# A change to a kernel

A Trainium2 kernel in raw Bass. Each change is traced through the code before it is run; then its result is given, and at the end why.

## The inputs

From the reference program:

~~~python
D_MODEL = 1024
BATCH = 1
SEQ = 256
DEPTH = 2
EXPAND = 2
WIDTH = EXPAND * D_MODEL
HEAD_DIM = 128
A_HEADS = WIDTH // HEAD_DIM
B_HEADS = WIDTH // HEAD_DIM
N_A = DEPTH // 2
N_B = DEPTH - N_A
CHUNK = 64
Q_BLOCK = 128
EPS = 1e-6
HEAD_DIM_2 = 64
A_HEADS_2 = 8
A_KV_HEADS = 2
A_WIDTH = A_HEADS_2 * HEAD_DIM_2
A_KV_WIDTH = A_KV_HEADS * HEAD_DIM_2
IDX_HEADS = 4
IDX_DIM = 64
IDX_SCALE = (IDX_HEADS * IDX_DIM) ** -0.5
TOPK_MAX = 256
POOL_WINDOWS = (2, 4, 8, 16)
POOL_GROUP = 128
POOL_WIDTH = POOL_GROUP * len(POOL_WINDOWS)
EVEN_MIX_WIDTH = A_WIDTH + POOL_WIDTH
EVEN_IN_COLS = A_WIDTH + 2 * A_KV_WIDTH + IDX_HEADS * IDX_DIM + IDX_DIM + IDX_HEADS + POOL_WIDTH
C_HEADS = 16
C_WIDTH = C_HEADS * HEAD_DIM_2
D_FF = -(-8 * D_MODEL // (3 * 256)) * 256
N_EVEN = (DEPTH + 1) // 2
N_ODD = DEPTH // 2
_drawn_inputs = setup_inputs
def setup_inputs(seed=0):
    out = dict(first_inputs(seed))
    for name, value in second_inputs(seed + 1).items():
        if name != "x":
            out[name + "_2"] = value
    return out
def setup_inputs(seed=0):
    import zlib
    import numpy as np
    out = dict(_drawn_inputs(seed))
    spreads = {}
    factors = {'norm_g': 4.352,
     'a_onorm_g': 6.526,
     'kv_mod_b': 7.15,
     'kv_norm_g': 8.0,
     'kv_fb': 3.01,
     'k_norm_g': 8.0,
     'b_q_norm_g': 8.0,
     'ev_q_norm_g_2': 5.831,
     'ev_k_norm_g_2': 8.0,
     'norm_ffn_g_2': 5.614,
     'ev_pool_scale_2': 5.528}
    for name, (base, spread) in spreads.items():
        noise = np.random.default_rng([zlib.crc32(name.encode()), seed]).standard_normal(out[name].shape)
        drawn = base * np.exp(spread * noise) if base else spread * noise
        out[name] = __import__('jax').numpy.asarray(drawn.astype(out[name].dtype))
    for name, factor in factors.items():
        out[name] = (out[name] * factor).astype(out[name].dtype)
    return out
~~~

## The kernel

This version passes the check below. Parts that the changes do not touch are left out, as marked.

~~~python
from contextlib import ExitStack
import numpy as np
import concourse.bass as bass
from concourse import mybir
from concourse.alu_op_type import AluOpType as ALU
ACT = mybir.ActivationFunctionType
F32 = mybir.dt.float32
F32R = mybir.dt.float32r
I32 = mybir.dt.int32
X = mybir.AxisListType.X
P = 128
D = 1024
T = 256
NT = T // P
KD = D // P
W = 2048
HA = W // P
# ... lines 18 to 30 left out
LOW = -3e38
# ... lines 32 to 105 left out
def build(nc, a, const, mask, out):
# ... lines 107 to 109 left out
    FIRST = {}
    for n, (s, _) in enumerate(UNITS):
        FIRST.setdefault(s, n)
    with ExitStack() as ctx:
        def sb(name, shape, dt=F32):
            return ctx.enter_context(nc.sbuf_tensor(name, shape, dt))
        def sem(name):
            return ctx.enter_context(nc.semaphore(name))
        raw = sb("raw_weights", [P, NRAW, PIECE])
        w_hi = sb("w_hi", [P, NSPLIT * PART], F32R)
        w_lo = sb("w_lo", [P, NSPLIT * PART], F32R)
        with nc.sbuf_tensor("act_f32", [P, 2, 16 * T], F32) as act_f32:
            pass
        act_hi = sb("act_hi", [P, 16, T], F32R)
        act_lo = sb("act_lo", [P, 16, T], F32R)
        f_parts = sb("f_parts", [48, T], F32R)
        f_pick = sb("f_pick", [48, HA], F32R)
        big = sb("big", [P, 5, ARRAY])
# ... lines 128 to 139 stand in the diff
        inv_count = cst[:, 1280:1344].rearrange("p (g t) -> p g t", g=4)
        def grid(n, heads=HA):
            return big[:, n, 0:heads * T].rearrange("p (h t) -> p h t", h=heads)
        xn = big[:, 4, 0:NT * D].rearrange("p (t n) -> p t n", t=NT)
        SELF, KV = 0, KD
# ... lines 145 to 161 left out
        eps_t = small[:, 110:111]
# ... lines 163 to 173 left out
        def fox_chunk(h):
            return (KD + h) % HA
        def square_bank(n):
            return ps[:, 4 if 8 <= n < 16 else 4 + n % 2, :]
# ... lines 178 to 185 left out
        c_in, ident_in, masks_in, rows_a_in, rows_b_in, x_in, gate_b_in, out_stored = (sem(n) for n in (
            "c_in", "ident_in", "masks_in", "rows_a_in", "rows_b_in", "x_in", "gate_bias_in", "out_stored"))
# ... lines 188 to 190 left out
        unit_ready = sem("unit_ready")
# ... lines 192 to 209 left out
        for n, piece in enumerate(PIECES):
# ... lines 211 to 217 left out
            elif kind == "forget":
                src = by_k(slot(n)[:, 0:KD * HA]).rearrange("p k (a n) -> p k a n", a=1)
                add_half(n, src.to_broadcast([P, KD, 8, HA]), lambda v: v.rearrange("p (k a n) -> p k a n", k=KD, a=8))
            elif kind == "ev_small":
                w = by_k(slot(n)[:, 0:KD * 68])
                src = w[:, :, 0:HD2].rearrange("p k (a n) -> p k a n", a=1)
                add_half(n, src.to_broadcast([P, KD, 2, HD2]), lambda v: v.rearrange("p (k a n) -> p k a n", k=KD, a=2))
                add_half(n, w[:, :, 64:68], lambda v: by_k(v[:, 0:KD * 4]))
            elif kind == "ev_kv":
                w = by_k(slot(n))
                for g in range(2):
                    src = w[:, :, g * HD2:(g + 1) * HD2].rearrange("p k (a n) -> p k a n", a=1)
                    add_half(n, src.to_broadcast([P, KD, 2, HD2]),
                             lambda v: v.rearrange("p (k a n) -> p k a n", k=KD, a=2))
# ... lines 232 to 251 left out
        def wait_read(eng, stage, i):
            u = FIRST[stage] + i
            eng.wait_ge(unit_free[UNITS[u][1]], before(UNITS[u][1], u))
# ... lines 255 to 269 left out
        def st(name):
            if name not in S:
                S[name] = sem(name)
            return S[name]
# ... lines 274 to 280 stand in the diff
                     "ev_mixed "
                     "ds_logits ds_max ds_exp ds_prob ds_turned ds_tcopied ds_o ds_out "
                     "up_silu g_full g_hi sb_z sb_ln sb_soft sb_masked sb_log sb_exp sb_sel sb_o sb_out"
# ... lines 284 to 290 left out
        def piece_dma(n):
# ... lines 292 to 303 left out
            if kind == "forget":
                return by_k(s[:, 0:KD * HA]), col_tile(a["kv_w"], 2 * W, HA)
            if kind == "b_in":
                return wide, col_tile(a["b_w_in"][0], T * i, T)
            if kind == "ev_small":
                return by_k(s[:, 0:KD * 68]), col_tile(a["ev_w_in_2"][0], 1024, 68)
# ... lines 310 to 325 left out
        v_rows = [act_f32[:, t, KD * T:] for t in range(NT)]
        kst_sb = work[:, 0:512].rearrange("p (b t k) -> p b t k", b=2, t=2)
        att_sb = work[:, 512:1024].rearrange("p (b t c) -> p b t c", b=2, t=2)
        state = work[:, 1024:1792].rearrange("p (b n v) -> p b n v", b=2, n=3)
        o_sq = work[:, 1792:2304].rearrange("p (b t) -> p b t", b=2)
        o_r = work[:, 2304:2816].rearrange("p (b t) -> p b t", b=2)
        o_tmp = work[:, 2816:3072]
        o_full = work[:, 3072:3584].rearrange("p (b t) -> p b t", b=2)
        h_full = work[:, 2560:3584].rearrange("p (b n) -> p b n", b=2)
# ... lines 335 to 341 stand in the diff
        prob = big[:, 4, 768:768 + 3 * S3].rearrange("p (b n) -> p b n", b=3)
        probT = work[:, 2048:2048 + 2 * S3].rearrange("p (b n) -> p b n", b=2)
        evq = big[:, 0, 0:1024].rearrange("p (c t) -> p c t", c=4)
# ... lines 345 to 362 left out
        silu_a = work[:, 0:512].rearrange("p (b t) -> p b t", b=2)
        g_full = work[:, 512:1024].rearrange("p (b t) -> p b t", b=2)
        odq, odk = grid(0, 8), big[:, 0, 2048:4096].rearrange("p (h t) -> p h t", h=8)
        odv = big[:, 1, 0:2048].rearrange("p (t n) -> p t n", t=NT)
        def sb_ln_t(i):
            return work[:, (i % 2) * S3:(i % 2) * S3 + S3]
        def sb_brk(i):
            return work[:, (2 + i % 3) * S3:(2 + i % 3) * S3 + S3]
        def sb_prob(i):
            return work[:, (5 + i % 3) * S3:(5 + i % 3) * S3 + S3]
        block = ctx.enter_context(nc.Block())
        vec_rows = [work[:, 0:P], work[:, P:2 * P]]
        c_row = work[0:KD, 2 * P:3 * P]
        ROWS_A = sum(n for _, n in VEC_A)
        def vector_rows(eng, vecs, rows, sem_):
            r = 0
            for name, n in vecs:
                src = a[name]
                if len(src.shape) == 2:
                    src = src.rearrange("a b -> (a b)")
                eng.dma_start(rows[r:r + n, :], src.rearrange("(r c) -> r c", c=P)).then_inc(sem_, 16)
# ... lines 384 to 389 stand in the diff
            vector_rows(pool, VEC_B, vec_rows[1], rows_b_in)
            r = sum(n for _, n in VEC_B)
            for i, name in enumerate(("ev_q_norm_g_2", "ev_k_norm_g_2")):
                for half in range(2):
# ... lines 394 to 400 stand in the diff
                pool.wait_ge(done, i + 1)
                pool.tensor_copy(act_hi[:, chunk, :], full).then_inc(st("out_hi"), 1)
                outs[0] += 1
                pool.wait_ge(st("out_hi"), outs[0])
                pool.tensor_tensor(act_lo[:, chunk, :], full, act_hi[:, chunk, :].bitcast(F32), ALU.subtract)\
                    .then_inc(freed, 1)
            outs = [0]
            for h in range(HA):
                split_output(h, o_full[:, h % 2, :], st("ot_ready"), st("ot_split"), h)
            pool.wait_ge(x_done, 4)
            pool.dma_start(gate[:, :], a["mod_b"][1:2, 2 * D:3 * D].to_broadcast([P, D])).then_inc(gate_b_in, 16)
            for u in range(4):
                pair = slice(2 * u, 2 * u + 2)
                wait_read(pool, "norm1", u)
                pool.tensor_copy(act_hi[:, pair, :], h_self[:, pair, :]).then_inc(self_hi, 1)
# ... lines 416 to 425 stand in the diff
            pool.wait_ge(st("fx_out"), HA)
            pool.memset(u_pad[:, :, 0:PAD], 0.0)
            pool.memset(run_a[:, 0:PAD], 0.0)
            link(pool.memset(run_b[:, 0:PAD], 0.0))
            for g in range(4):
# ... lines 431 to 438 left out
                pool.tensor_tensor(mixed[:, g, 0:PAD], src[:, PAD:2 * PAD], inv_count[:, g, :], ALU.mult)
                link(pool.tensor_scalar(mixed[:, g, PAD:], src[:, 2 * PAD:], 1.0 / step, None, ALU.mult))
                pool.tensor_tensor(mixed[:, g, :], mixed[:, g, :], u[:, PAD:], ALU.subtract).then_inc(st("ev_mixed"), 1)
            for c in range(HE // 2):
                split_output(c, o_full[:, c % 2, :], st("ds_out"), st("ds_split"), OUT2 + c)
            for i in range(HO + 3):
# ... lines 445 to 454 left out
                if i >= 4 and i % 2 == 0:
                    c = (i - 4) // 2
                    split_output(c, o_full[:, c % 2, :], st("sb_out"), st("sb_split"), OUT2 + c)
        down_half = {}
        @block.tensor
        def _(pe):
# ... lines 461 to 469 left out
            def used(s, ins=None):
                if ins is None:
                    half_use[s] = (unit_ready, unit[0])
# ... lines 473 to 484 left out
            def close_unit(ins, s):
                ins.then_inc(unit_ready, 1)
                unit_half[unit[0] - 1] = s
            def features(dst, s, base, fresh=None):
                wh, wl = by_k(half_flat(w_hi, s)), by_k(half_flat(w_lo, s))
                if fresh is not None:
                    if fresh < 2:
                        lo_sem, count = h_lo, 4 * fresh
                    else:
                        lo_sem, count = unit_free["v"], before("v", FIRST[f"norm{fresh}"]) - 1
# ... lines 495 to 501 left out
                    for k in range(KD):
                        if k % 2 == 0:
                            pe.wait_ge(lo_sem, count + k // 2 + 1)
# ... lines 505 to 520 left out
            def project_tokens(stage, kind, base):
                banks = [open_unit(stage) for _ in range(NT)]
                for piece in range(2):
# ... lines 524 to 530 left out
                    for t in range(NT):
# ... lines 532 to 539 left out
                        if piece == 1:
                            ins.then_inc(unit_ready, 1)
# ... lines 542 to 587 left out
            def norm(j):
                first = unit[0]
                banks = [open_unit(f"norm{j}") for _ in range(4)]
                for t in range(NT):
                    for k in range(KD):
# ... lines 593 to 596 left out
                        if t == NT - 1 and k % 2 == 1:
                            ins.then_inc(unit_ready, 1)
# ... lines 599 to 612 left out
            pe.wait_ge(ident_in, 16)
            pe.transpose(ps[:, 5, 0:KD], c_row, ident[0:KD, 0:KD]).then_inc(c_turned, 1)
# ... lines 615 to 679 left out
            def square_sums(h):
                pe.wait_ge(st("osq_ready"), h + 1)
                pe.matmul(ps[:, 2 + h % 2, T:2 * T], ones, o_sq[:, h % 2, :], start=True, stop=True)\
# ... lines 683 to 697 left out
                    square_sums(i - 3)
            pe.wait_ge(st("o_used"), HA)
# ... lines 700 to 723 stand in the diff
            used(s)
            pe.wait_ge(self_lo, 4)
# ... lines 726 to 745 left out
            def fox_logits(h):
                if h % 2 == 0:
                    wait_read(pe, "q", h // 2)
                if h == 0:
                    pe.wait_ge(st("nf_ready"), 1)
                    pe.wait_ge(st("hrstd_ready"), 8)
# ... lines 752 to 769 left out
            def fox_pv(h):
# ... lines 771 to 773 left out
                if h >= 1:
                    pe.wait_ge(st("fx_out"), h)
# ... lines 776 to 778 left out
                pe.matmul(bank[:, P:T], vh(0), probT[:, h % 2, P:2 * P], start=True, stop=False)
                pe.matmul(bank[:, P:T], vh(1), probT[:, h % 2, 2 * P:3 * P], start=False, stop=True)\
                    .then_inc(st("fx_o"), 1)
# ... lines 782 to 788 stand in the diff
                    fox_logits(i - 4)
                if i < HA:
                    s = next_half("b_in")
# ... lines 792 to 797 left out
                elif i < HA + 2:
# ... lines 799 to 803 left out
                    pe.wait_ge(st("fx_split"), i - HA + 1)
                    out_parts(s, fox_chunk(i - HA), [p for p in range(4) if p != spare], i == HA)
                    late.append(s)
                else:
                    if late:
                        wait_read(pe, "q", 7)
                        for k, s in enumerate(late):
                            used(s, out_parts(s, fox_chunk(k), [spare], k == 0))
                        late = []
                    pe.wait_ge(st("fx_split"), i - HA + 1)
                    out_half("b_out", fox_chunk(i - HA), False, False)
                if i >= 5:
                    fox_pv(i - 5)
            for k in range(5, HA):
                pe.wait_ge(st("fx_split"), k + 1)
                out_half("b_out", fox_chunk(k), False, k == HA - 1)
            norm(2)
            count = 16
# ... lines 822 to 826 left out
            wh, wl = (by_k(half_flat(w, s)[:, 0:KD * 4]) for w in (w_hi, w_lo))
            wait_lo(s)
            for t in range(NT):
                dst, tok = bank[:, T + 4 * t:T + 4 * t + 4], slice(t * P, (t + 1) * P)
                for k in range(KD):
                    pe.matmul(dst, act_hi[:, k, tok], wh[:, k, :], start=(k == 0), stop=False)
                    pe.matmul(dst, act_lo[:, k, tok], wh[:, k, :], start=False, stop=False)
                    ins = pe.matmul(dst, act_hi[:, k, tok], wl[:, k, :], start=False, stop=(k == KD - 1))
# ... lines 835 to 854 left out
            for t in range(NT):
                dst, tok = bank[:, t * P:(t + 1) * P], slice(t * P, (t + 1) * P)
                for k in range(KD):
                    pe.matmul(dst, act_hi[:, k, tok], wh[:, k, :], start=(k == 0), stop=False)
                    pe.matmul(dst, act_lo[:, k, tok], wh[:, k, :], start=False, stop=False)
                    ins = pe.matmul(dst, act_hi[:, k, tok], wl[:, k, :], start=False, stop=(k == KD - 1))
# ... lines 861 to 872 stand in the diff
                    wait_read(pe, "ev_q", 1)
                rows = slice(HD2 * (h % 2), HD2 * (h % 2) + HD2)
                for t in range(NT):
# ... lines 876 to 902 left out
            raw_use[n] = (unit_ready, unit[0])
            out_project("ev_out", 8, OUT2, lambda k: pe.wait_ge(st("ds_split"), k + 1) if k < 4 else
                        wait_read(pe, "ev_pool", (k - 4) // 2))
            def feed_forward(layer, xs, fresh):
                def up(i):
# ... lines 908 to 911 left out
                    for j in range(2):
                        s = next_half("w3")
                        features(banks[j][:, T:2 * T], s, SELF).then_inc(unit_ready, 1)
                        half_use[s] = (unit_ready, unit[0] - 1 + j)
# ... lines 916 to 991 left out
            norm(5)
            feed_forward(1, 20, 5)
# ... lines 994 to 1000 stand in the diff
                dst, src = piece_dma(n)
                sp.dma_start(dst, src).then_inc(loaded[n % NRAW], 16)
                if n == 2:
                    vector_rows(sp, VEC_A, vec_rows[0], rows_a_in)
                if n == 6:
                    sp.dma_start(x[:, :, :], a["x"][0].rearrange("(t p) n -> p t n", p=P)).then_inc(x_in, 16)
            for t in range(NT):
                sp.wait_ge(x_done, 4 * 5 + 2 * (t + 1))
                sp.dma_start(out[0, t * P:(t + 1) * P, :], x[:, t, :]).then_inc(out_stored, 16)
            sp.wait_ge(out_stored, 16 * NT)
        @block.scalar
        def _(act):
            def link(ins):
                then("act", act, ins)
# ... lines 1015 to 1025 left out
            def unit_of(stage, i):
                u = FIRST[stage] + i
                advance(unit_half[u] + NSPLIT - 1)
                act.wait_ge(unit_ready, u + 1)
# ... lines 1030 to 1032 left out
            def norm(j, base, scale, shift=None):
                ln_exp_tables()
                for t in range(NT):
                    for n in range(2):
# ... lines 1037 to 1042 left out
                        if n == 0:
                            link(act.activation(mean_eps, ssum[:, 0:1], ACT.Identity, scale=1.0 / D, bias=eps_t))
                    link(act.activation(rstd[:, t:t + 1], ssum[:, 1:2], ACT.Ln, scale=1.0 / D, bias=mean_eps))
                    act.activation(rstd[:, t:t + 1], rstd[:, t:t + 1], ACT.Exp, scale=-0.5).then_inc(rstd_done, 1)
                if j == 0:
                    act.wait_ge(mod_read, 4)
                for u in range(4):
                    act.wait_ge(unit_ready, FIRST[f"norm{j}"] + u + 1)
                    for k in (2 * u, 2 * u + 1):
                        ins = scaled(act_hi[:, base + k, :], j, k, scale, shift)
                    ins.then_inc(h_hi, 1)
            def scaled(dst, j, k, scale, shift):
                bank = unit_bank(FIRST[f"norm{j}"] + k // 2)
                return act.activation(dst, bank[:, (k % 2) * T:(k % 2 + 1) * T], ACT.Identity, scale=scale[:, k:k + 1],
                                      bias=0.0 if shift is None else shift[:, k:k + 1])
            act.wait_ge(c_turned, 1)
            act.activation(silu_c, ps[:, 5, 0:KD], ACT.Silu).then_inc(silu_c_ready, 1)
# ... lines 1060 to 1072 left out
            def logs(g):
                for h in range(4 * g, 4 * g + 4):
                    act.activation(fz_b[:, h, :], fz_b[:, h, :], ACT.Ln, scale=one_m_lb[:, h:h + 1],
                                   bias=lb[:, h:h + 1]).then_inc(st("ln_ready"), 1)
            def exps(g):
                sl = slice(4 * g, 4 * g + 4)
                act.wait_ge(st("scan_ready"), g + 1)
                act.activation(q_dec[:, sl, :], fz_b[:, sl, :], ACT.Exp).then_inc(st("exp_ready"), 1)
                act.activation(k_in[:, sl, :], fz_b[:, sl, :], ACT.Exp, scale=-1.0).then_inc(st("exp_ready"), 1)
                act.wait_ge(st("spread_ready"), g + 1)
                act.activation(k_st[:, sl, :], k_st[:, sl, :], ACT.Exp).then_inc(st("spread_exp"), 1)
            logs(0)
            for g in range(4):
                e = unit_half[FIRST["a_i"] + 2 * g + 1]
# ... lines 1087 to 1096 left out
            for u in range(8):
                advance(unit_half[FIRST["a_q"] + u] + NSPLIT - 1)
# ... lines 1099 to 1107 left out
            advance(unit_half[FIRST["a_g"] + 7] + NSPLIT)
            def o_scale(h):
# ... lines 1110 to 1112 left out
                link(act.activation(o_r[:, h % 2, :], ps[:, 2 + h % 2, T:2 * T], ACT.Ln,
                                    scale=1.0 / P, bias=eps_t))
                act.activation(o_r[:, h % 2, :], o_r[:, h % 2, :], ACT.Exp, scale=-0.5).then_inc(st("orstd_ready"), 1)
# ... lines 1116 to 1136 left out
            count = [0]
            normed_units = [("k", i) for i in range(8)] + [("q", i) for i in range(8)] + [
                ("ev_k", 0), ("ev_q", 0), ("ev_q", 1)]
            def square_unit(stage, i):
                n = count[0]
                bank = unit_of(stage, i)
                if n >= 2:
                    act.wait_ge(st("hssq_ready"), n - 1)
                act.activation(h_sq[:, n % 2, :], bank, ACT.Square).then_inc(st("hsq_ready"), 1)
# ... lines 1146 to 1155 stand in the diff
                    scale_unit(i - 1, P)
            for u in range(8):
                bank = unit_of("v", u)
# ... lines 1159 to 1165 left out
            link(act.activation(f_a, bank[0:HA, 0:T], ACT.Abs, bias=forget_b))
            link(act.activation(f_a, f_a, ACT.Exp, scale=-1.0))
            act.activation(f_a, f_a, ACT.Ln, bias=1.0).then_inc(st("f_ln"), 1)
# ... lines 1169 to 1172 left out
            def softmax_heads(pre, heads):
                for i in range(heads + 2):
                    if i < heads:
# ... lines 1176 to 1178 left out
                        for t, q in enumerate((Q0, Q1)):
                            c = 2 * (i % 2) + t
                            ins = act.activation(prob[:, i % 3, q], lg[:, i % 2, q], ACT.Exp,
                                                 bias=row_neg[:, c:c + 1], accum_out=row_sum[:, c:c + 1])
# ... lines 1183 to 1192 left out
            advance(unit_half[FIRST["g"] + 7] + NSPLIT - 1)
            for i in range(HA + 5):
# ... lines 1195 to 1204 left out
                if 4 <= i < HA + 4:
# ... lines 1206 to 1209 left out
                    for t, q in enumerate((Q0, Q1)):
                        c = 2 * (h % 2) + t
                        ins = act.activation(prob[:, h % 3, q], lg[:, h % 2, q], ACT.Exp,
                                             bias=row_neg[:, c:c + 1], accum_out=row_sum[:, c:c + 1])
                    ins.then_inc(st("fx_exp"), 1)
                advance(unit_half[FIRST["g"] + 7] + NSPLIT + i - (i > HA))
# ... lines 1216 to 1254 left out
            def take_queries(u):
                bank = unit_of(f"od_q{u}", 0)
                act.activation(odq[:, 2 * u:2 * u + 2, :], bank.rearrange("p (h t) -> p h t", h=2), ACT.Copy,
                               scale=float(HD2 ** -0.5)).then_inc(unit_free["a"], 1)
# ... lines 1259 to 1263 left out
            for i in range(HO + 2):
                if i >= 2:
# ... lines 1266 to 1269 left out
                    act.activation(sb_prob(h), ps[:, 4 + h % 3, 0:S3], ACT.Exp).then_inc(st("sb_exp"), 1)
                if i < HO:
# ... lines 1272 to 1276 left out
                    act.activation(sb_ln_t(i), sb_ln_t(i), ACT.Ln, bias=1.0).then_inc(st("sb_ln"), 1)
# ... lines 1278 to 1285 left out
        def _(dve):
            def link(ins):
                then("dve", dve, ins)
            split, piece_at = [0], [8]
            def advance(upto):
                while split[0] <= min(upto, len(HALVES) - 1):
# ... lines 1292 to 1300 left out
                    dve.tensor_tensor(half_view(w_lo, s), HALVES[s][2], half_view(w_hi, s).bitcast(F32),
                                      ALU.subtract).then_inc(lo_done, 1)
                    split[0] += 1
            def unit_of(stage, i):
                u = FIRST[stage] + i
                advance(unit_half[u] + NSPLIT - 1)
                dve.wait_ge(unit_ready, u + 1)
                return unit_bank(u)
            def normalize(j):
                for t in range(NT):
                    dve.wait_ge(rstd_done, 2 * j + t + 1)
                    for n in range(2):
                        sl = slice(n * HALF, (n + 1) * HALF)
                        dve.tensor_scalar(xn[:, t, sl], x[:, t, sl], rstd[:, t:t + 1], None, ALU.mult).then_inc(xn_done, 1)
            def norm(j, base, scale, shift):
                if j > 0:
                    normalize(j)
                for u in range(4):
# ... lines 1319 to 1337 left out
                    dve.tensor_tensor(act_lo[:, base + 2 * u:base + 2 * u + 2, :],
                                      h_full[:, b, :].rearrange("p (k t) -> p k t", k=2),
                                      act_hi[:, base + 2 * u:base + 2 * u + 2, :].bitcast(F32),
                                      ALU.subtract).then_inc(h_lo, 1)
# ... lines 1342 to 1377 left out
            def mod_take(m):
# ... lines 1379 to 1385 left out
                dst, c, bias, b, gain = dest[m]
                if gain is None:
                    dve.tensor_tensor(dst[:, c:c + 4], bank[:, 0:4], bias[:, b:b + 4], ALU.add).then_inc(mod_read, 1)
                else:
                    link(dve.scalar_tensor_tensor(out=mod_tmp, in0=bank[:, 0:4], scalar=1.0, in1=bias[:, b:b + 4],
                                                  op0=ALU.add, op1=ALU.add))
                    dve.tensor_tensor(dst[:, c:c + 4], mod_tmp, gain, ALU.mult).then_inc(mod_read, 1)
# ... lines 1393 to 1418 left out
            dve.wait_ge(masks_in, 32)
            def scans(g):
# ... lines 1421 to 1428 left out
                dve.tensor_tensor(dst, part[:, :, CHUNK - 1:CHUNK].to_broadcast([P, 4 * NC, CHUNK]), part,
                                  ALU.subtract).then_inc(st("spread_ready"), 1)
            def decayed_keys(g):
# ... lines 1432 to 1435 left out
                for h in range(4 * g, 4 * g + 4):
                    for k in (k_in, k_st):
                        dve.scalar_tensor_tensor(out=k[:, h, :], in0=k_in0[:, h, :], scalar=one_m_lb[:, h:h + 1],
                                                 in1=k[:, h, :], op0=ALU.mult, op1=ALU.mult)\
                            .then_inc(st("kin_ready"), 1)
            scans(0)
            for g in range(4):
                e = unit_half[FIRST["a_i"] + 2 * g + 1]
# ... lines 1444 to 1449 left out
            for u in range(8):
# ... lines 1451 to 1454 left out
                dve.tensor_tensor(q_dec[:, sl, :], bank.rearrange("p (h t) -> p h t", h=2), q_dec[:, sl, :], ALU.mult)\
                    .then_inc(unit_free["v"], 1)
            advance(unit_half[FIRST["a_g"] + 7] + NSPLIT - 1)
            mod_take(13)
            dve.wait_ge(unit_free["a"], before("a", FIRST["a_g"] + 7))
            def o_out(h):
# ... lines 1461 to 1463 left out
                dve.scalar_tensor_tensor(out=o_tmp, in0=ps[:, 2 + h % 2, 0:T], scalar=col["a_onorm_g"][:, h:h + 1],
                                         in1=o_r[:, h % 2, :], op0=ALU.mult, op1=ALU.mult).then_inc(st("o_used"), 1)
# ... lines 1466 to 1468 left out
                dve.tensor_tensor(o_full[:, h % 2, :], o_tmp, silu_g[:, h, :], ALU.mult).then_inc(st("ot_ready"), 1)
            for i in range(HA + 4):
# ... lines 1471 to 1479 left out
                if 1 <= i < HA + 1:
# ... lines 1481 to 1485 left out
                    for n in range(1, NC - 1):
                        ins = dve.scalar_tensor_tensor(out=state[:, h % 2, n, :], in0=state[:, h % 2, n - 1, :],
                                                       scalar=dl[:, h, n:n + 1], in1=ps[:, h % 2, n * P:(n + 1) * P],
                                                       op0=ALU.mult, op1=ALU.add)
# ... lines 1490 to 1495 left out
            def normed(stage, i, n, dst, gain):
                bank = unit_of(stage, i)
                if n < 7:
                    advance(unit_half[FIRST[stage] + i] + NSPLIT + 1)
                if n == 7:
# ... lines 1501 to 1507 stand in the diff
            bank = unit_of("forget", 0)
            dve.wait_ge(fb_in, 16)
            dve.tensor_scalar(f_b, bank[0:HA, 0:T], forget_b, 0.0, ALU.add, ALU.min).then_inc(st("f_min"), 1)
            dve.wait_ge(st("f_ln"), 1)
            link(dve.tensor_tensor(f_b, f_a, f_b, ALU.subtract))
# ... lines 1513 to 1518 left out
            dve.tensor_tensor(f_parts[32:48, :], neg_f, f_parts[0:HA, :].bitcast(F32), ALU.subtract)\
                .then_inc(st("nf_ready"), 1)
            mod_take(15)
            last_g = unit_half[FIRST["g"] + 7]
            for u in range(8):
                advance(unit_half[FIRST["g"] + u] + NSPLIT - 1)
            dve.wait_ge(unit_free["a"], before("a", FIRST["g"] + 7))
            def softmax_heads(pre, heads, bias, output):
                for i in range(heads + 4):
                    if i < heads:
# ... lines 1529 to 1532 left out
                        for t, q in enumerate((Q0, Q1)):
                            ins = dve.tensor_tensor_reduce(out=lg[:, i % 2, q], in0=ps[:, 4 + i % 2, q], in1=bias[:, q],
                                                           scale=1.0, scalar=LOW, op0=ALU.add, op1=ALU.max,
                                                           accum_out=row_max[:, c + t:c + t + 1])
                        link(ins)
                        dve.tensor_scalar(row_neg[:, c:c + 2], row_max[:, c:c + 2], -1.0, None, ALU.mult)\
                            .then_inc(st(pre + "_max"), 1)
                    if 1 <= i < heads + 1:
# ... lines 1541 to 1544 left out
                        for t, q in enumerate((Q0, Q1)):
                            ins = dve.tensor_scalar(prob[:, h % 3, q], prob[:, h % 3, q], row_inv[:, c + t:c + t + 1],
                                                    None, ALU.mult)
# ... lines 1548 to 1550 left out
            def fox_out(h):
                dve.wait_ge(st("fx_o"), h + 1)
                if h >= 2:
                    dve.wait_ge(st("fx_split"), h - 1)
                dve.tensor_tensor(o_full[:, h % 2, :], ps[:, 7, 0:T], silu_g2[:, h, :], ALU.mult)\
                    .then_inc(st("fx_out"), 1)
            for i in range(HA + 6):
                if i >= 6:
                    fox_out(i - 6)
                if 4 <= i < HA + 4:
# ... lines 1561 to 1565 left out
                    for t, q in enumerate((Q0, Q1)):
                        ins = dve.tensor_tensor_reduce(out=lg[:, h % 2, q], in0=ps[:, 5, q], in1=causal[:, q],
                                                       scale=1.0, scalar=LOW, op0=ALU.add, op1=ALU.max,
                                                       accum_out=row_max[:, c + t:c + t + 1])
                    link(ins)
                    dve.tensor_scalar(row_neg[:, c:c + 2], row_max[:, c:c + 2], -1.0, None, ALU.mult)\
# ... lines 1572 to 1574 left out
                if i >= 3 and i % 2 == 1 and i <= 17:
                    n = (i - 3) // 2
                    bank = unit_bank(FIRST["q"] + n)
# ... lines 1578 to 1584 stand in the diff
                    c = 2 * (h % 2)
                    dve.wait_ge(st("fx_exp"), h + 1)
                    link(dve.reciprocal(row_inv[:, c:c + 2], row_sum[:, c:c + 2]))
                    for t, q in enumerate((Q0, Q1)):
                        ins = dve.tensor_scalar(prob[:, h % 3, q], prob[:, h % 3, q], row_inv[:, c + t:c + t + 1],
                                                None, ALU.mult)
# ... lines 1591 to 1594 left out
            e = unit_half[FIRST["ev_i"] + 1] + NSPLIT
            advance(e - 1)
            wait_read(dve, "ev_i", 1)
            for h in range(HIDX):
                dve.wait_ge(st("ev_relu"), h + 1)
                for t, q in enumerate((Q0, Q1)):
                    wcol = w_idx[:, 4 * t + h:4 * t + h + 1]
                    if h == 0:
                        ins = dve.tensor_scalar(score[:, q], relu_s[:, h % 2, q], wcol, None, ALU.mult)
                    else:
                        ins = dve.scalar_tensor_tensor(out=score[:, q], in0=relu_s[:, h % 2, q], scalar=wcol,
                                                       in1=score[:, q], op0=ALU.mult, op1=ALU.add)
# ... lines 1607 to 1609 left out
            def choose(q, n, ahead):
# ... lines 1611 to 1621 left out
                link(dve.tensor_scalar(rest, cnt, -1.0, float(TOPK), ALU.mult, ALU.add))
                link(dve.tensor_tensor_scan(sel_pre[:, 0:n], sel_eq[:, 0:n], sel_eq[:, 0:n], 0.0, ALU.add, ALU.max))
                link(dve.scalar_tensor_tensor(out=sel_eq[:, 0:n], in0=sel_pre[:, 0:n], scalar=rest, in1=sel_eq[:, 0:n],
                                              op0=ALU.is_le, op1=ALU.mult))
                link(dve.tensor_tensor(sel_gt[:, 0:n], sel_gt[:, 0:n], sel_eq[:, 0:n], ALU.add))
                link(dve.tensor_scalar(sel_gt[:, 0:n], sel_gt[:, 0:n], -FAR, FAR, ALU.mult, ALU.add))
# ... lines 1628 to 1632 left out
            choose(Q0, P, unit_half[FIRST["ev_q"] + 1] + NSPLIT)
            def ds_out(h):
                if h % 2 == 1:
# ... lines 1636 to 1638 left out
                    dve.tensor_copy(o_full[:, (h // 2) % 2, :], ps[:, (h // 2) % 2, 0:T]).then_inc(st("ds_out"), 1)
            advance(unit_half[FIRST["ev_u"] + 1] + NSPLIT)
            softmax_heads("ds", HE, ev_bias_t, ds_out)
            for pair in range(2):
                bank = unit_of("ev_pool", pair)
                for j in range(2):
                    g = 2 * pair + j
                    link(dve.tensor_scalar(pooled[:, g, :], bank[:, j * T:(j + 1) * T],
                                           col["ev_pool_scale_2"][:, g:g + 1], None, ALU.mult))
# ... lines 1648 to 1654 left out
            def feed_forward(layer):
                for c in range(FC):
# ... lines 1657 to 1659 left out
                    dve.tensor_tensor(g, bank[:, T:2 * T], silu_a[:, c % 2, :], ALU.mult).then_inc(st("g_full"), 1)
# ... lines 1661 to 1680 left out
            for i in range(HO + 3):
# ... lines 1682 to 1690 left out
                if i >= 4 and i % 2 == 0:
# ... lines 1692 to 1695 left out
                    dve.tensor_copy(o_full[:, (h // 2) % 2, :], ps[:, 7, 0:T]).then_inc(st("sb_out"), 1)
# ... lines 1697 to 1702 left out
def shape_constants():
    p = np.arange(P)
    ident = np.eye(P)
    ones = np.ones((P, P))
    ones64 = (p[:, None] // HD2 == p[None, :] // HD2).astype(float)
# ... lines 1708 to 1711 left out
    count = np.concatenate([1.0 / np.minimum(np.arange(1, 17), w) for w in (2, 4, 8, 16)])
    count = np.broadcast_to(count, (P, 64))
    const = np.concatenate([ident, ones, ones64, neg_after, -ones, causal, go, count], axis=1).astype(np.float32)
    m = ((p[:, None] // CHUNK == p[None, :] // CHUNK) & (p[:, None] <= p[None, :])).astype(np.int32)
    return np.ascontiguousarray(const), np.ascontiguousarray(np.concatenate([m, m], axis=1))
# ... lines 1717 to 1720 left out
def kernel(**inputs):
# ... lines 1722 to 1729 left out
    const, mask = shape_constants()
# ... lines 1731 to 1737 left out
~~~

## The check

Each version is built for the chip and then run in the instruction-level simulator with its race detector on. The run must end, and the outputs must be finite and agree with the reference within bounds. A version can fail by a data race, a semaphore race, a deadlock, NaN or inf, wrong values, a read of memory that it has not written, or a refusal by the build. The simulator fills memory that was never written with NaN and refuses most reads of bytes that still belong to an earlier tile.

## Change 1, to the kernel above

~~~diff
--- before.py
+++ after.py
@@ -128,12 +128,16 @@
         x = sb("x", [P, NT, D])
         gate = sb("gate", [P, D])
         acc = sb("acc", [P, 2, HALF])
-        cst = sb("cst", [P, const.shape[1]])
+        cst_r = sb("cst", [P, const.shape[1]], F32R)
+        cst = cst_r[:, :].bitcast(F32)
         att_mask = sb("att_mask", [P, 2, P], I32)
         cols = sb("cols", [P, 256])
         small = sb("small", [P, 256])
+        with nc.sbuf_tensor("work_rounded", [P, 3584], F32R) as work_r:
+            pass
         work = sb("work", [P, 3584])
         ident, ones, ones64 = cst[:, 0:128], cst[:, 128:256], cst[:, 256:384]
+        ones_r, ones64_r = cst_r[:, 128:256], cst_r[:, 256:384]
         neg_after, neg_ones = cst[:, 384:512], cst[:, 512:640]
         causal = cst[:, 640:1024]
         chunk_go = cst[:, 1024:1280]
@@ -274,7 +278,7 @@
         for name in ("sig_ready ln_ready scan_ready exp_ready spread_ready spread_exp kin_ready "
                      "out_hi ot_split fx_split ds_split sb_split kst_turned kst_copied att_ready att_masked even_states state_ready state_saved o_ready "
                      "osq_ready ossq_ready orstd_ready o_used ot_ready "
-                     "hsq_ready hssq_ready hrstd_ready "
+                     "hsq_ready hsq_hi hsq_lo hssq_ready hrstd_ready "
                      "f_min f_ln nf_ready "
                      "fx_logits fx_max fx_exp fx_prob fx_turned fx_tcopied fx_o fx_out "
                      "ev_rel ev_relu ev_score_used "
@@ -335,7 +339,9 @@
         h_self = big[:, 4, NT * D:].rearrange("p (k t) -> p k t", k=KD)
         kN, v2_rows, qN, silu_g2 = grid(0), big[:, 1, :].rearrange("p (t n) -> p t n", t=NT), grid(2), grid(3)
         h_sq = work[:, 0:1024].rearrange("p (b n) -> p b n", b=2)
-        h_r = work[:, 1024:2048].rearrange("p (b n) -> p b n", b=2)
+        h_r = work[:, 1024:1536]
+        h_sq_hi = work_r[:, 1536:2048]
+        h_sq_lo = work_r[:, 0:1024].rearrange("p (b n) -> p b n", b=2)
         f_a, f_b = work[0:HA, 2048:2048 + T], work[0:HA, 2304:2304 + T]
         neg_f = work[0:HA, 2688:2688 + T]
         lg = big[:, 4, 0:2 * S3].rearrange("p (b n) -> p b n", b=2)
@@ -384,6 +390,7 @@
                 r += n
         @block.gpsimd
         def _(pool):
+            pool.dma_start(cst_r[:, 0:256], const[:, 0:256].bitcast(F32R)).then_inc(ident_in, 16)
             pool.memset(vec_rows[1], 0.0).then_inc(pool_chain, 1)
             pool.wait_ge(pool_chain, 1)
             pool.wait_ge(mod_summed, 8)
@@ -394,7 +401,7 @@
                     pool.dma_start(vec_rows[1][r + i:r + i + 1, HD2 * half:HD2 * (half + 1)], a[name])\
                         .then_inc(rows_b_in, 16)
             pool.dma_start(gate[:, :], a["mod_b"][0:1, 2 * D:3 * D].to_broadcast([P, D])).then_inc(gate_b_in, 16)
-            pool.dma_start(cst[:, 256:], const[:, 256:]).then_inc(masks_in, 16)
+            pool.dma_start(cst_r[:, 256:], const[:, 256:].bitcast(F32R)).then_inc(masks_in, 16)
             pool.dma_start(att_mask[:, :, :], mask.rearrange("p (t c) -> p t c", t=2)).then_inc(masks_in, 16)
             pool.dma_start(forget_b, a["kv_fb"].rearrange("(h a) -> h a", a=1)).then_inc(fb_in, 16)
             def split_output(i, full, done, freed, chunk):
@@ -416,10 +423,26 @@
                 pool.wait_ge(self_hi, u + 1)
                 pool.tensor_tensor(act_lo[:, pair, :], h_self[:, pair, :], act_hi[:, pair, :].bitcast(F32),
                                    ALU.subtract).then_inc(self_lo, 1)
-            for h in range(HA):
-                if h == KD:
-                    pool.wait_ge(unit_ready, FIRST["q"] + 8)
-                split_output(h, o_full[:, h % 2, :], st("fx_out"), st("fx_split"), fox_chunk(h))
+            def split_squares(n):
+                pool.wait_ge(st("hsq_ready"), n + 1)
+                if n >= 1:
+                    pool.wait_ge(st("hssq_ready"), n)
+                pool.tensor_copy(h_sq_hi, h_sq[:, n % 2, :]).then_inc(st("hsq_hi"), 1)
+                pool.wait_ge(st("hsq_hi"), n + 1)
+                pool.tensor_tensor(h_sq_lo[:, n % 2, :], h_sq[:, n % 2, :], h_sq_hi.bitcast(F32), ALU.subtract)\
+                    .then_inc(st("hsq_lo"), 1)
+            for n in range(8):
+                split_squares(n)
+            for i in range(2, HA + 6):
+                if i % 2 == 0 and i <= HA:
+                    split_squares(8 + (i - 2) // 2)
+                if i >= 6:
+                    h = i - 6
+                    if h == KD:
+                        pool.wait_ge(unit_ready, FIRST["q"] + 8)
+                    split_output(h, o_full[:, h % 2, :], st("fx_out"), st("fx_split"), fox_chunk(h))
+            for n in range(16, 19):
+                split_squares(n)
             def link(ins):
                 then("pool", pool, ins)
             chain["pool"] = 1
@@ -700,24 +723,25 @@
             out_project("a_out", HA, 0, lambda k: pe.wait_ge(st("ot_split"), k + 1))
             norm(1)
             def head_square_sums(mat, count):
-                pe.wait_ge(st("hsq_ready"), count + 1)
+                pe.wait_ge(st("hsq_lo"), count + 1)
                 if 8 <= count < 16:
                     pe.wait_ge(st("hrstd_ready"), count)
                 elif count >= 2:
                     pe.wait_ge(st("hrstd_ready"), count - 1)
-                pe.matmul(square_bank(count), mat, h_sq[:, count % 2, :], start=True, stop=True)\
+                pe.matmul(square_bank(count), mat, h_sq_hi, start=True, stop=False)
+                pe.matmul(square_bank(count), mat, h_sq_lo[:, count % 2, :], start=False, stop=True)\
                     .then_inc(st("hssq_ready"), 1)
             pe.wait_ge(x_done, 4)
             for n in range(8):
                 project_features("k", "kv", KV, 1 if n == 0 else None)
                 if n >= 1:
-                    head_square_sums(ones, n - 1)
+                    head_square_sums(ones_r, n - 1)
                 for m in mod_end.get(("kv", n), ()):
                     mod_columns(m)
             for n in range(4):
                 project_tokens("v", "kv", KV)
                 if n == 0:
-                    head_square_sums(ones, 7)
+                    head_square_sums(ones_r, 7)
             bank = open_unit("forget")
             s = next_half("forget")
             close_unit(features(bank[:, 0:T], s, KV), s)
@@ -782,7 +806,7 @@
             late = []
             for i in range(HA + 5):
                 if i >= 3 and i % 2 == 1 and i <= 17:
-                    head_square_sums(ones, 8 + (i - 3) // 2)
+                    head_square_sums(ones_r, 8 + (i - 3) // 2)
                 if 5 <= i:
                     fox_turn(i - 5)
                 if 4 <= i < HA + 4:
@@ -861,12 +885,12 @@
             close_unit(ins, s)
             used(s)
             pe.wait_ge(st("ev_relu"), HIDX)
-            head_square_sums(ones64, 16)
+            head_square_sums(ones64_r, 16)
             project_features("ev_q", "ev_q", SELF)
             project_features("ev_q", "ev_q", SELF)
-            head_square_sums(ones64, 17)
+            head_square_sums(ones64_r, 17)
             project_features("ev_u", "ev_u", SELF)
-            head_square_sums(ones64, 18)
+            head_square_sums(ones64_r, 18)
             project_features("ev_u", "ev_u", SELF)
             def ds_logits(h, bank):
                 if h == 0:
@@ -994,7 +1018,6 @@
         @block.sync
         def _(sp):
             sp.dma_start(c_row, a["c"].rearrange("a (r c) -> (a r) c", c=P)).then_inc(c_in, 16)
-            sp.dma_start(cst[:, 0:256], const[:, 0:256]).then_inc(ident_in, 16)
             for n in range(len(PIECES)):
                 if n >= NRAW:
                     sp.wait_ge(*raw_use[n - NRAW])
@@ -1146,10 +1169,10 @@
                 count[0] += 1
             def scale_unit(n, size):
                 act.wait_ge(st("hssq_ready"), n + 1)
-                if n >= 2:
-                    wait_read(act, *normed_units[n - 2])
-                link(act.activation(h_r[:, n % 2, :], square_bank(n), ACT.Ln, scale=1.0 / size, bias=eps_t))
-                act.activation(h_r[:, n % 2, :], h_r[:, n % 2, :], ACT.Exp, scale=-0.5).then_inc(st("hrstd_ready"), 1)
+                if n >= 1:
+                    wait_read(act, *normed_units[n - 1])
+                link(act.activation(h_r, square_bank(n), ACT.Ln, scale=1.0 / size, bias=eps_t))
+                act.activation(h_r, h_r, ACT.Exp, scale=-0.5).then_inc(st("hrstd_ready"), 1)
             for i in range(8):
                 square_unit("k", i)
                 if i >= 1:
@@ -1501,7 +1524,7 @@
                     advance(unit_half[FIRST["v"] + 1])
                 dve.wait_ge(st("hrstd_ready"), n + 1)
                 dve.scalar_tensor_tensor(out=dst, in0=bank.rearrange("p (h t) -> p h t", h=2), scalar=gain,
-                                         in1=h_r[:, n % 2, :].rearrange("p (h t) -> p h t", h=2),
+                                         in1=h_r.rearrange("p (h t) -> p h t", h=2),
                                          op0=ALU.mult, op1=ALU.mult).then_inc(unit_free["v"], 1)
             for i in range(8):
                 normed("k", i, i, kN[:, 2 * i:2 * i + 2, :], col["k_norm_g"])
@@ -1578,7 +1601,7 @@
                     dve.wait_ge(st("hrstd_ready"), 8 + n + 1)
                     dve.scalar_tensor_tensor(
                         out=qN[:, 2 * n:2 * n + 2, :], in0=bank.rearrange("p (h t) -> p h t", h=2), scalar=q_gain,
-                        in1=h_r[:, n % 2, :].rearrange("p (h t) -> p h t", h=2), op0=ALU.mult, op1=ALU.mult)\
+                        in1=h_r.rearrange("p (h t) -> p h t", h=2), op0=ALU.mult, op1=ALU.mult)\
                         .then_inc(unit_free["v"], 1)
                 if 4 <= i < HA + 4:
                     h = i - 4
~~~

### Trace

**Step 1, the hunks in order.**
1. `cst_r` is an F32R tensor and `cst` is its F32 view. `work_r` is opened and closed just before `work`, both [P, 3584]. `ones_r` and `ones64_r` are new.
2. New semaphores `hsq_hi` and `hsq_lo`.
3. `h_r` shrinks to `work[:, 1024:1536]`. `h_sq_hi` takes 1536:2048. `h_sq_lo` overlays `h_sq` at 0:1024.
4. Constant DMAs: the `ident_in` load moves from SP to Pool, and both constant loads write F32R.
5. Pool gets `split_squares`: 8 for k, 8 interleaved in the fox loop, 3 for ev.
6. `head_square_sums` waits on `hsq_lo` and issues two F32R matmuls.
7. The five call sites take the F32R matrices.
8. The SP load is removed.
9. `scale_unit` waits for reader n-1 and uses a single `h_r`.
10. The two DVE readers use that `h_r`.

**Step 2, allocation.** Does `work_r` cover the same bytes as `work`? Both are 3584*4 = 14336 bytes per partition, and the first scope closes immediately before the second opens. `act_f32` is overlaid on `act_hi`/`act_lo` in the same manner, and `v_rows` uses that overlay. The `cst` size is unchanged, so no space is added. `cst` is now an AP, and its uses (`cst[:, 1280:1344].rearrange`, column slices) are AP operations.

**Step 3, the constant loads.** Is a DMA into F32R legal on its queue? The Trainium skill's DMA page says a float32r destination always casts and that a cast needs the GpSimd queue. Both loads are on `pool`, and the SP load is gone. `ident_in` still receives exactly 16, from one DMA, against `pe.wait_ge(ident_in, 16)`. `masks_in` still receives 16+16 for 32. The identity load is Pool's first instruction, with no wait in front, so PE's first transpose cannot starve.

Does the rounding hurt? Identity and ones are exact. The causal column needs only a large negative number. `inv_count` holds values such as 1/3, and these may now be rounded; they are read only in `mixed[:, g, 0:PAD]`. That is a small relative error on 16 tokens. It is finite, and the bound is not printed, so some risk remains.

**Step 4, operand legality.** `pe.matmul(square_bank(count), mat, h_sq_hi, start=True, stop=False)` has F32R on both sides, 512 moving columns, and an FP32 output of one 2 KiB bank. The second matmul has `start=False` in the same bank, so it adds to the first. Pool writes the two operands through F32R views, as it already does for `act_hi` and `act_lo`. Pool touches only SBUF. The high part plus the remainder times an exact one recovers nearly the full square.

**Step 5, the buffers of the squares.** Run n = 0, 1, 2.
- n=0: ACT squares into slot 0, and `hsq_ready`=1. Pool copies to `h_sq_hi`, waits for `hsq_hi`>=1, and subtracts in place over slot 0; `hsq_lo`=1. PE waits for 1, runs both matmuls, and `hssq_ready`=1.
- n=1: slot 1. Pool waits for `hsq_ready`>=2 and `hssq_ready`>=1, so PE has read the previous `h_sq_hi`. Its own subtract, which also read it, precedes that PE matmul through `hsq_lo`.
- n=2: ACT rewrites slot 0 after `hssq_ready`>=1, so PE has finished with `h_sq_lo` slot 0.
- n=18: `hsq_ready`>=19 and `hssq_ready`>=18.

The increment sits on the second matmul; the skill's TensorE page says MATMULs complete in program order, so it covers the first. In-place subtraction has equal addresses for input and output, element by element.

**Step 6, the single `h_r`.** `scale_unit(n)` waits on `wait_read(act, *normed_units[n - 1])`. The use `count = before("v", ...) - 1` with `k // 2 + 1` added shows that `before` counts the unit itself, so the wait means DVE has read `h_r` for n-1. The write-after-read is closed. The Ln and Exp remain linked, and DVE waits for `hrstd_ready` n+1.

**Step 7, deadlock in the k stage.** ACT now waits one reader sooner. At iteration i+2, ACT runs `square_unit("k", i+2)` and then `scale_unit(i+1)`, which waits for DVE's `normed(i)`. That first calls `advance(unit_half[...] + NSPLIT + 1)`, which may need ACT's high half at that index. ACT's `unit_of` for i+2 has already advanced to `unit_half[u_{i+2}] + NSPLIT - 1`, at least the same number when each unit has at least one half. So the margin is sufficient. The half needs PE to have released the half after unit i, which unit i+1 uses; it precedes unit i+2. For n=7, the place of `scale_unit(7)` near the v loop is left out. If it follows `unit_of("v", 0)`, the same count closes for k6.

**Step 8, the fox loop on Pool.** At i=2 Pool splits square 8; PE needs it at i=3. At i=8 it splits 11, then output 2; PE sums 11 at i=9. At i=14 it splits 14 and then waits for all q units before output 8. PE's i=15 begins with `head_square_sums(14)`, already provided, and then finishes q7. Pool at i=16 splits 15, used by PE at i=17, and then emits output 10.

Could outputs be held back too long? DVE's `fox_out(h)` at i=h+6 waits for `fx_split`>=h-1, i.e. Pool's i=h+4. For h=12 (DVE i=18), output 10 follows square 15, whose DVE reader is at i=17. DVE at i=17 runs `fox_out(11)` needing only output 9 (Pool i=15), ahead of square 15. No cycle appears. ACT's exact square positions are left out, but PE's odd-iteration schedule requires them by then.

**Step 9, the ev stage.** Squares 16 to 18 precede Pool's `wait_ge(st("fx_out"), HA)` and memsets. PE sums 16, 17 and 18 before the second `ev_u`, and no printed line before them waits for `ev_mixed`. `scale_unit(18)` now needs the ev_q0 reader, which needs `hrstd_ready` 18 from scale 17. DVE's place for those reads is left out. An intervening DVE wait on later ACT work is the remaining deadlock possibility.

**Step 10, reuse of 1536:2048.** Earlier tenants are `state` (to 1792) and `o_sq` (from 1792). PE has consumed both before the first k unit, and Pool follows through `unit_ready`, ACT and `hsq_ready`. `f_a` starts at 2048 and `probT` at 2048, so neither overlaps. The old second `h_r` slot held this range during the k and q stages and for square 17. Some later ev lines are left out.

**Step 11, weighing.** No fault follows from the printed lines. The riskiest new access is Pool's rewrite of the only `h_sq_hi`, closed by `pool.wait_ge(st("hssq_ready"), n)`. Next comes the single `h_r`, closed by `wait_read(act, *normed_units[n - 1])`. Residual risks are a hidden ordering in the ev stage and the rounded `inv_count`. The forecast is a pass.

Verdict before the run: it passes the check (chance of passing: 77 in 100).

### Result

The version passed the check.

## Why change 1 passed

A near version read memory that it had not written, or went out of bounds:

~~~text
RuntimeError: Attempt to read data for sbuf tensor cst_rounded (id: 18) accessed memory that's potentially conflicting with
  - cst (line 115, 
~~~

From that version to this one:

~~~diff
--- before.py
+++ after.py
@@ -129,7 +129,6 @@
         gate = sb("gate", [P, D])
         acc = sb("acc", [P, 2, HALF])
-        with nc.sbuf_tensor("cst_rounded", [P, const.shape[1]], F32R) as cst_r:
-            pass
-        cst = sb("cst", [P, const.shape[1]])
+        cst_r = sb("cst", [P, const.shape[1]], F32R)
+        cst = cst_r[:, :].bitcast(F32)
         att_mask = sb("att_mask", [P, 2, P], I32)
         cols = sb("cols", [P, 256])
@@ -392,4 +391,5 @@
         @block.gpsimd
         def _(pool):
+            pool.dma_start(cst_r[:, 0:256], const[:, 0:256].bitcast(F32R)).then_inc(ident_in, 16)
             pool.memset(vec_rows[1], 0.0).then_inc(pool_chain, 1)
             pool.wait_ge(pool_chain, 1)
@@ -402,5 +402,5 @@
                         .then_inc(rows_b_in, 16)
             pool.dma_start(gate[:, :], a["mod_b"][0:1, 2 * D:3 * D].to_broadcast([P, D])).then_inc(gate_b_in, 16)
-            pool.dma_start(cst[:, 256:], const[:, 256:]).then_inc(masks_in, 16)
+            pool.dma_start(cst_r[:, 256:], const[:, 256:].bitcast(F32R)).then_inc(masks_in, 16)
             pool.dma_start(att_mask[:, :, :], mask.rearrange("p (t c) -> p t c", t=2)).then_inc(masks_in, 16)
             pool.dma_start(forget_b, a["kv_fb"].rearrange("(h a) -> h a", a=1)).then_inc(fb_in, 16)
@@ -1019,5 +1019,4 @@
         def _(sp):
             sp.dma_start(c_row, a["c"].rearrange("a (r c) -> (a r) c", c=P)).then_inc(c_in, 16)
-            sp.dma_start(cst[:, 0:256], const[:, 0:256]).then_inc(ident_in, 16)
             for n in range(len(PIECES)):
                 if n >= NRAW:
~~~

The place that could most easily have broken is the read of the constants through an F32R name. `ones_r` and `ones64_r` are slices of `cst_r`, and `head_square_sums` feeds them to PE.

In the near version `cst_r` was a separate tensor, `cst_rounded`, laid under `cst`. Both constant loads wrote `cst`, on SP and on Pool. Nothing in the lines that differ wrote under the rounded name. The message refuses a read "for sbuf tensor cst_rounded" because it conflicts with `cst`. The reader was likely the first matmul with `ones_r`; the message does not print the instruction.

Here `cst_r = sb("cst", ..., F32R)` is the only owner, and `cst = cst_r[:, :].bitcast(F32)` is a view of it. Both loads write `cst_r`, from Pool. A skill page on DMA explains the queue: a float32r destination always casts, and only GpSimd may cast.

`work_r` and `work` remain two tensors over the same bytes. They hold because each read uses the name that last wrote the bytes. ACT writes and Pool reads `h_sq` under `work`. Pool writes `h_sq_hi` and `h_sq_lo` under `work_r`, where PE reads them.

The deciding rule, that most reads must use the tensor that last wrote the bytes, comes from the message and the stated check.

On a chip. No chip run of this version is shown, and a pass in the simulator leaves that open.

The trace in hindsight. The forecast was right. Step 3 came nearest to the deciding point: it checked that both loads write F32R from Pool and that `ident_in` still gets 16.

One count in the trace is false. Step 1 speaks of five call sites, but the diff changes six calls of `head_square_sums`: three take `ones_r` and three take `ones64_r`. All six are converted, so the forecast does not depend on it.

Step 2 was incomplete. It closed the overlay of `work_r` on equal bytes, 3584*4 = 14336, and on the likeness to `act_f32`. It did not ask under which tensor name each byte is written before it is read. That is exactly what stopped the near version.

The result settles the doubt about rounded `inv_count` values: they stay within the check's bounds. It also settles the possible ev-stage deadlock in the simulator. Steps 7 to 9 rested partly on left-out lines: the place of `scale_unit(7)`, ACT's square positions in the fox loop and DVE's ev reads.

To carry over. When a change adds an F32R name over existing F32 bytes, trace each read through the new name to a write under that same tensor. For constants loaded once by DMA, check that the load targets the owning tensor and is issued from GpSimd if it casts.
